# Hybrid layer: stick-breaking attention, gated delta rule, convolutional feed-forward, paged decode

A Trainium2 kernel in Tile, and a series of changes to it. Each change is traced through the code, then its result is given.

Weight products stream through `weights` on the sync queue, are split into a high and a low `F32R` part, and accumulate in the two `mm` PSUM tiles with three matmul terms per chunk. Generator chains on named lanes (`sb`, `inv`, `gdn0` and `gdn1` among them) trace the attention, block-inverse and delta-rule steps; only the front chain of a lane advances, either when the clock reaches the lane's due time or when `drain` runs it to the end. `mmq` and `trq` place chain matmuls behind the last product matmul through `issue_after`. Paged decode gathers keys and values with indirect DMAs, and per-head results pass through DRAM tiles such as `qd_`, `ed` and `mixd`. The framework derives the semaphores from tile accesses, while the trace order of first writes and last reads decides whether a pool's slots come free.

## The kernel

This version passes the check below. Parts that the changes do not touch are left out, as marked.

~~~python
import collections
import contextlib
import numpy as np
import concourse.bass as bass
import concourse.tile as tile
from concourse import mybir
F32 = mybir.dt.float32
F32R = mybir.dt.float32r
I32 = mybir.dt.int32
AF = mybir.ActivationFunctionType
ALU = mybir.AluOpType
AX = mybir.AxisListType
PSUM = bass.MemoryType.PSUM
DRAM = bass.MemoryType.DRAM
P = 128
D = 2048
T = 512
B = 8
TOK = T + B
HALF = TOK // 2
H = 8
HD = 128
KC = D // P
FF = 5504
FC = FF // P
FGROUPS = [9, 9, 9, 8, 8]
PAST = 2048
PAGE = 128
NPAGE = PAST // PAGE
DC = 4
NDC = HD // DC
SCALE = HD ** -0.5
EPS = 1e-6
NEG = -1e30
LATE = 30000
WB = (2, 2, 3)
VSPLIT = 4
AFTER = 2
MXB = 7
KK = 9.0
G_Q, G_KT, G_V, G_P, G_S, G_O = 9.0, 2.6, 19.5, 3.2, 3.2, 8.0
S_Z, S_Z2, S_L, S_PI, S_E, S_N = 1.9, 1.95, 11.0, 2.6, 4.5, 3.2
I_L = 3.2
SBC = 5
EARLY = 3000
PPT = 12
SQ = [4]
PARTS = [[0, 1, 2, 3] + list(range(8, 16)), [4, 5, 6, 7]]
CST = ["ident", "upper", "tri", "carry", "mbias", "seld", "selg", "maskb", "ra", "rb"]
CSTW = [128, 128, 128, 128, 128, 32, 64, 8, 128, 128]
CSTO = {n: sum(CSTW[:i]) for i, n in enumerate(CST)}
VEC = ["attn", "ffn", "ple", "final", "sbn", "gdnn", "sbb", "sbbd", "alog", "dt", "alogp", "dtp", "gcw", "fcw"]
VECW = [16, 16, 16, 16, 1, 1, 8, 2, 8, 8, 1, 1, 96, 129]
VECO = {n: sum(VECW[:i]) for i, n in enumerate(VEC)}
# ... lines 55 to 76 left out
def program(tc, i, o):
    nc = tc.nc
    V, S, G, PE = nc.vector, nc.scalar, nc.gpsimd, nc.tensor
    stack = {"left": [], "right": []}
    def pool(name, bufs, side="left", **kw):
        p = tc.tile_pool(name=name, bufs=bufs, side=side, reuse_waits="tile", **kw)
        e = p.__enter__()
        stack[side].append(p)
        return e
    def close(side="left", n=1):
        for _ in range(n):
            stack[side].pop().__exit__(None, None, None)
    dram = tc.tile_pool(name="scr", bufs=1, space=DRAM)
    dp = dram.__enter__()
    mp = pool("mm", 2, space=PSUM)
    ps_pool = pool("ps", 1, space=PSUM)
    cp = pool("cst", 1)
    ap_ = pool("act", 1)
    wp = pool("wts", 3)
    tp = pool("start", 2)
    def mmt(name):
        return mp.tile([P, 2, 512], F32, name=name, tag="mm")
    def pst(name, tag="ps", bufs=1):
        return ps_pool.tile([P, 512], F32, name=name, tag=tag, bufs=bufs)
    flip = [0]
    def psr(name):
        flip[0] ^= 1
        return pst(name, f"rec{flip[0]}")
    cst = cp.tile([P, sum(CSTW)], F32, name="cst")
    vec = cp.tile([P, sum(VECW)], F32, name="vec")
    eps = cp.tile([P, 1], F32, name="eps")
    epsq = cp.tile([P, 1], F32, name="epsq")
    zero = cp.tile([P, 1], F32, name="zero")
    warm = cp.tile([P, 1], F32, name="warm")
    ones = cp.tile([P, P], F32, name="ones")
    slowr = cp.tile([P, P], F32R, name="slowr")
    def C(n):
        return ones if n == "ones" else cst[:, CSTO[n]:CSTO[n] + CSTW[CST.index(n)]]
    def VC(n, k=0, w=1):
        return vec[:, VECO[n] + k:VECO[n] + k + w]
# ... lines 117 to 120 left out
    def pv(t):
        return t[:, :, 0:256]
    def sv(t):
        return t[:, :, 256:260]
    def two(t):
        return t.rearrange("p (a c) -> p a c", a=2)
    def n4(t):
        return t.rearrange("p (n c) -> p n c", n=4)
    def q260(t):
        return t.rearrange("p (a c) -> p a c", a=2)
    class later:
        def __init__(self, by):
            self.by = by
        def __enter__(self):
            tc.cur_priority = tc.cur_priority + self.by
        def __exit__(self, *a):
            tc.cur_priority = tc.cur_priority - self.by
    def act_tiles(k):
        hi = ap_.tile([P, TOK], F32R, name=f"ah{k}")
        lo = ap_.tile([P, TOK], F32R, name=f"al{k}")
        return hi, lo
    def split_scaled(src, w, hi, lo):
        S.activation(hi, src, AF.Copy, scale=w)
        V.scalar_tensor_tensor(lo, src, w, hi.bitcast(F32), op0=ALU.mult, op1=ALU.subtract)
    def split(src, hi, lo):
        S.copy(hi, src)
        V.tensor_tensor(lo, src, hi.bitcast(F32), op=ALU.subtract)
    lanes = {}
    clock = [0.0]
    last_mm = [None]
    def spawn(lane, chain):
        lanes.setdefault(lane, [0.0, collections.deque()])[1].append(chain)
    def advance(lane):
        try:
            lane[0] = clock[0] + next(lane[1][0])
        except StopIteration:
            lane[1].popleft()
    def tick(us):
        clock[0] += us
        for lane in lanes.values():
            while lane[1] and lane[0] <= clock[0]:
                advance(lane)
    def drain(*names):
        for n in names:
            while n in lanes and lanes[n][1]:
                advance(lanes[n])
    def mmq(out, lhsT, rhs, start=True, stop=True):
        with tc.issue_after(last_mm[0]):
            return PE.matmul(out, lhsT=lhsT, rhs=rhs, start=start, stop=stop)
    def trq(out, x):
        with tc.issue_after(last_mm[0]):
            return PE.transpose(out, x, C("ident"))
    def load_logexp():
        return S.add_instruction(mybir.InstLoadActFuncSet(name=nc.get_next_instruction_name(), act_func_set_id=6,
                                                          engine=mybir.EngineType.Activation, ins=[], outs=[]))
    evacs = []
    last_wl = [None]
    def weights(src, n, cols=P, after=None, eng=None, pool=None):
        w = wp.tile([P, 8, P], F32, name="w", bufs=WB[0])[:, :n, :cols]
        wh = (pool or wp).tile([P, 8, P], F32R, name="wh", bufs=4 if pool else WB[1])[:, :n, :cols]
        wl = wp.tile([P, 8, P], F32R, name="wl", bufs=WB[2])[:, :n, :cols]
        nc.sync.dma_start(w, src)
        with contextlib.ExitStack() as st:
            if after is not None:
                st.enter_context(tc.issue_after(after))
            S.copy(wh, w)
        last_wl[0] = (eng or V).tensor_tensor(wl, w, wh.bitcast(F32), op=ALU.subtract).ins
        return wh, wl
    def products(srcs, units, acts, cols=P, eng=None, pool=None):
        pss = [mmt("mm") for _ in srcs]
        nk = len(acts)
        after = evacs[-2] if len(evacs) > 2 else None
        k = 0
        for u in units:
            ws = [weights(src[:, k:k + u], u, cols, after, eng, pool) for src in srcs]
            for kk in range(u):
                for ps, w in zip(pss, ws):
# ... lines 198 to 200 left out
        return pss
    def mm3(ps, wh, wl, act, first, last):
        hi, lo = act
        for n, (a, b) in enumerate(((wh, hi), (wh, lo), (wl, hi))):
            for hf in range(2):
                last_mm[0] = PE.matmul(ps[:, hf, 0:HALF], lhsT=a, rhs=b[:, hf * HALF:(hf + 1) * HALF],
                                       start=(first and n == 0), stop=(last and n == 2)).ins
    def product(src, units, acts, cols=P):
        return products([src], units, acts, cols)[0]
    def add_square(acc, src, first):
        if first:
            S.activation(acc, src, AF.Square)
        else:
            t = tp.tile([P, TOK], F32, name="sqt", bufs=SQ[0])
            S.activation(t, src, AF.Square)
            V.tensor_tensor(acc, acc, t, op=ALU.add)
    def rstd_of(parts, rp):
        v = tp.tile([P, TOK], F32, name="var", bufs=1)
        r = rp.tile([P, TOK], F32, name="rb", bufs=1)
        t = tp.tile([P, TOK], F32, name="sd", bufs=1)
# ... lines 221 to 232 left out
    acc = tp.tile([P, TOK], F32, name="acc", bufs=1)
    ppd = [dp.tile([P, TOK], F32, name=f"ppd{m}") for m in range(KC)]
    p_act = []
    def load_p(k):
        xr = tp.tile([P, TOK], F32, name="pr")
        nc.sync.dma_start(xr, i["p"][k])
        hi = tp.tile([P, TOK], F32R, name=f"ph{k}", bufs=1)
        lo = tp.tile([P, TOK], F32R, name=f"pl{k}", bufs=1)
        split(xr, hi, lo)
        p_act.append((hi, lo))
    xrs, sqs = [], [acc]
    def load_x(n):
        for k in range(len(xrs), len(xrs) + n):
            xr = tp.tile([P, TOK], F32, name=f"xr{k}", bufs=1)
# ... lines 247 to 251 left out
            else:
                t = tp.tile([P, TOK], F32, name=f"sq{k}", bufs=1)
                S.activation(t, xr, AF.Square)
                sqs.append(t)
            xrs.append(xr)
    def w_pp(j, lo=0, hi=8):
        return weights(i["w_pp"][j][:, lo:hi], hi - lo, eng=G if j else V)
    ppts = []
    def project(m, wh, wl, c):
# ... lines 261 to 263 left out
        t = tp.tile([P, TOK], F32, name="ppt", bufs=PPT)
# ... lines 265 to 289 left out
    slow = tp.tile([P, P], F32, name="slow", bufs=1)
# ... lines 291 to 307 left out
    rstd = [None]
    def w_in(m):
        return product(i["w_in"][m], (8, 8), x_act)
    first = products([i["w_in"][0], i["w_in"][1]], (8, 8), x_act, eng=G, pool=tp)
# ... lines 312 to 317 left out
    qs = [dpool.tile([P, 4, B], F32, name=f"qs{g}") for g in range(2)]
    ks = dpool.tile([P, H, B], F32, name="ks")
    vs = dpool.tile([P, H, B], F32, name="vs")
    mix_s = [cp.tile([P, w, B], F32, name=f"mix_s{w}_{j}") for j, w in enumerate((4, 4, 8))]
    mixd = [dp.tile([P, T], F32, name=f"mixd{k}") for k in range(2 * H)]
    pt = dpool.tile([P, 4], I32, name="pt")
    idx = dpool.tile([P, 2, NDC, 4], I32, name="idx")
# ... lines 325 to 329 left out
    def gather(src, g, dc):
        t = dpool.tile([P, 4, DC * PAGE], F32, name="kv", bufs=2)
        for pg in range(4):
            G.indirect_dma_start(out=t[:, pg], out_offset=None, in_=src,
                                 in_offset=bass.IndirectOffsetOnAxis(ap=idx[:, g, dc, pg:pg + 1], axis=0))
        return t.rearrange("p g (d t) -> p g d t", d=DC)
    def pstd(name):
        return pst(name, "dec")
    a2s = [None, None]
    def decode_k(g):
        if True:
            with later(-EARLY):
                qr = dpool.tile([P, P], F32, name="qr")
                V.tensor_copy(qr.rearrange("d (b h r) -> d b h r", b=B, h=4),
                              qs[g].rearrange("d h b -> d b h").unsqueeze(3).broadcast_to([P, B, 4, 4]))
                pq = pstd("pq")
                PE.transpose(pq[:, :P], qr, C("ident"))
                qd = dpool.tile([P, P], F32, name="qd")
                S.copy(qd, pq[:, :P])
            a2 = [dpool.tile([P, 4, PAGE], F32, name=f"dacc{j}") for j in range(2)]
            for dc in range(NDC):
                with later(LATE):
                    kt = gather(i["ck"], g, dc)
                    for d in range(DC):
                        dd = dc * DC + d
                        if dd < 2:
                            V.tensor_scalar(a2[dd], kt[:, :, d], qd[:, dd:dd + 1], None, op0=ALU.mult)
                        else:
                            V.scalar_tensor_tensor(a2[dd % 2], kt[:, :, d], qd[:, dd:dd + 1], a2[dd % 2],
                                                   op0=ALU.mult, op1=ALU.add)
            s, t1 = [x.rearrange("p a b -> p (a b)") for x in a2]
            V.tensor_tensor(s, s, t1, op=ALU.add)
            S.activation(s, s, AF.Identity, bias=VC("sbbd", g), scale=SCALE)
            S.activation(t1, s, AF.Abs)
            S.activation(t1, t1, AF.Exp, scale=-1.0)
            S.activation(t1, t1, AF.Ln, bias=1.0)
            V.scalar_tensor_tensor(t1, s, 0.0, t1, op0=ALU.max, op1=ALU.add)
            inc = dpool.tile([P, 8 * PAGE], F32, name="inc", tag="junk")[:, :T]
            V.tensor_tensor_scan(inc, t1, zero.broadcast_to([P, T]), 0.0, op0=ALU.add, op1=ALU.add)
            pc = pstd("pc")
            PE.matmul(pc[:, :1], lhsT=C("carry"), rhs=inc[:, T - 1:T], start=True, stop=True)
            nb = dpool.tile([P, 1], F32, name="nb")
            V.tensor_scalar(nb, pc[:, :1], -1.0, None, op0=ALU.mult)
            V.tensor_tensor(s, s, inc, op=ALU.subtract)
            S.activation(s, s, AF.Exp, bias=nb)
            a2s[g] = n4(s)
    ovs = [None, None]
    def decode_v(g, lo=0, hi=NDC):
        if True:
            if lo == 0:
                ovs[g] = dpool.tile([P, P], F32, name="ov")
            A, ov = a2s[g], ovs[g]
            for dc in range(lo, hi):
                with later(LATE):
                    vt = gather(i["cv"], g, dc)
                    for d in range(DC):
                        junk = n4(dpool.tile([P, 8 * PAGE], F32, name="junk")[:, :4 * PAGE])
                        V.scalar_tensor_tensor(junk, vt[:, :, d], 1.0, A, op0=ALU.mult, op1=ALU.mult,
                                               accum_out=ov[:, dc * DC + d:dc * DC + d + 1])
            if hi < NDC:
                return
            po = pstd("po")
            PE.matmul(po[:, :32], lhsT=ov, rhs=C("seld"), start=True, stop=True)
            of = dpool.tile([P, 32], F32, name="os")
            S.copy(of, po[:, :32])
            sq = dpool.tile([P, 32], F32, name="sqs")
            S.activation(sq, of, AF.Square)
            pn = pstd("pn")
            PE.matmul(pn[:, :32], lhsT=C("ones"), rhs=sq, start=True, stop=True)
            S.activation(sq, pn[:, :32], AF.Ln, bias=eps, scale=1.0 / HD)
            S.activation(sq, sq, AF.Exp, scale=-0.5)
            V.scalar_tensor_tensor(mix_s[g].rearrange("p h b -> p (h b)"), of, VC("sbn"), sq, op0=ALU.mult, op1=ALU.mult)
    OFF = [0, 512, 896, 1152]
    def evac_nat(ps, nat, smp):
        e = S.copy(two(nat), pv(ps))
        evacs.append(e.ins)
        S.copy(smp.rearrange("p (a b) -> p a b", a=2), sv(ps))
        return e
    last_evac = [None]
    qd_ = [dp.tile([P, T], F32, name=f"qd{h}") for h in range(H)]
    for h in range(H):
        ps = first[h] if h < 2 else w_in(h)
        q = hpool.tile([P, T], F32, name="q", bufs=3)
        evac_nat(ps, q, qs[h // 4][:, h % 4])
        nc.sync.dma_start(qd_[h], q)
    wab = hpool.tile([P, KC, 16], F32, name="wab")
    nc.sync.dma_start(wab, i["w_ab"])
    wabs = hpool.tile([P, KC, 32], F32R, name="wabs")
    S.copy(wabs[:, :, 0:16], wab)
    V.tensor_tensor(wabs[:, :, 16:32], wab, wabs[:, :, 0:16].bitcast(F32), op=ALU.subtract)
    ps = mmt("mm")
    for k in range(KC):
        for j, w in ((0, 32), (1, 16)):
            for hf in range(2):
                PE.matmul(ps[:w, hf, 0:HALF], lhsT=wabs[:, k, 0:w], rhs=x_act[k][j][:, hf * HALF:(hf + 1) * HALF],
                          start=(k + j == 0), stop=(k == KC - 1 and j == 1))
    ab = hpool.tile([P, TOK], F32, name="ab")[:32]
    S.copy(q260(ab), ps[:32, :, 0:HALF])
    abs_ = dpool.tile([32, 8], F32, name="abs")
# ... lines 429 to 433 left out
    abt = dpool.tile([P, 4, 2, 16], F32, name="abt")
    S.copy(abt.rearrange("p n a h -> p (n a h)"), pab[:, :P])
    V.tensor_tensor(abt[:, :, 0], abt[:, :, 0], abt[:, :, 1], op=ALU.add)
    def gates(a_in, b_in, alog, dt, shape, nm):
        g = dpool.tile([P] + shape, F32, name=f"{nm}g")
        be = dpool.tile([P] + shape, F32, name=f"{nm}b")
        t = dpool.tile([P] + shape, F32, name=f"{nm}t")
        ea = dpool.tile([P] + shape, F32, name=f"{nm}e")
# ... lines 442 to 458 left out
    eg = dpool.tile([P, 3, 4, 8], F32, name="eg")
    S.activation(eg.rearrange("p a n h -> p (a n h)"), pg[:, :96], AF.Exp)
    neg = dpool.tile([P, 4, 8], F32, name="neg")
    V.tensor_scalar(neg, eg[:, 0], -1.0, None, op0=ALU.mult)
    decode_k(0)
    close()
    sbp = pool("sb", 1, "right")
    hpool = pool("gdnk", 1)
    ipool = pool("inv", 1)
    ed = [dp.tile([P, T], F32, name=f"ed{h}") for h in range(H)]
    Es = []
    gs = [hpool.tile([P, 4, H], F32R, name=f"gs{j}") for j in range(2)]
    split(gt, *gs)
    def decays(h):
        mgs = []
        for j in range(2):
            mg = hpool.tile([P, T], F32R, name=f"mg{j}")
            if j:
                for n in range(4):
                    S.activation(n4(mg)[:, n], C("upper"), AF.Copy, scale=gs[1].bitcast(F32)[:, n, h:h + 1])
            else:
                V.tensor_tensor(n4(mg), C("upper").unsqueeze(1).broadcast_to([P, 4, P]),
                                gs[0].bitcast(F32)[:, :, h].unsqueeze(2).broadcast_to([P, 4, P]), op=ALU.mult)
            mgs.append(mg)
        yield 3.0
        pd = psr("pd")
        for j in range(2):
            mmq(pd, slowr, mgs[j], j == 0, j == 1)
        E = hpool.tile([P, T], F32, name="E", bufs=3)
        S.activation(E, pd, AF.Exp)
        V.tensor_tensor(n4(E), n4(E), C("upper").unsqueeze(1).broadcast_to([P, 4, P]), op=ALU.mult)
        nc.sync.dma_start(ed[h], E)
        Es.append(E)
    for h in range(2):
        spawn("d", decays(h))
    drain("d")
    ghist = dpool.tile([P, 24, B, 3], F32, name="ghist")
    nc.sync.dma_start(ghist, i["gconv"])
    gcp = dpool.tile([P, 24, 3], F32, name="gcp")
    cs = dpool.tile([P, 3, B, H], F32, name="cs")
    def conv(ps, rs, cw, hist, width, nm):
        hw = width - 1
        cb = tp.tile([P, hw + T + B * width], F32, name=f"cb{nm}")
        samp = cb[:, hw + T:].rearrange("p (b f) -> p b f", f=width)
        G.memset(cb[:, 0:hw], 0.0)
        cur = samp[:, :, hw].rearrange("p (a b) -> p a b", a=2)
        if rs is None:
            evacs.append(S.copy(two(cb[:, hw:hw + T]), pv(ps)).ins)
            S.copy(cur, sv(ps))
        else:
            V.tensor_tensor(two(cb[:, hw:hw + T]), pv(ps), pv(q260(rs)), op=ALU.mult)
            V.tensor_tensor(cur, sv(ps), sv(q260(rs)), op=ALU.mult)
        S.copy(samp[:, :, 0:hw], hist)
        L = T + B * width
        y = tp.tile([P, L], F32, name=f"y{nm}")
        S.activation(y, cb[:, 0:L], AF.Copy, scale=cw[:, 0:1])
        for j in range(1, width):
            V.scalar_tensor_tensor(y, cb[:, j:j + L], cw[:, j:j + 1], y, op0=ALU.mult, op1=ALU.add)
        return cb, samp, y, y[:, T:].rearrange("p (b f) -> p b f", f=width)[:, :, width - 1]
    def gdn_conv(part, h, nm, cpool):
        m = part * H + h
        ps = w_in(24 + m)
        cb, samp, y, ys = conv(ps, None, VC("gcw", 4 * m, 4), ghist[:, m], 4, "g")
        S.copy(gcp[:, m], cb[:, T:T + 3])
        S.copy(ghist[:, m], samp[:, :, 1:4])
        c = cpool.tile([P, T], F32, name=nm, bufs=1 if nm == "gv" else 2)
        S.activation(c, y[:, 0:T], AF.Silu)
        S.activation(cs[:, part, :, h], ys, AF.Silu)
        return c
    def square_sums(c):
        sq = dpool.tile([P, T], F32, name="sqn", tag="sqh")
        S.activation(sq, c, AF.Square)
        pn = pst("pn")
        for n in range(4):
            mmq(pn[:, n:n + 1], sq[:, P * n:P * n + P], C("ones")[:, 0:1])
        return pn[:, 0:4]
    zs = dpool.tile([P, H, B], F32, name="zs")
    kd = [dp.tile([P, T], F32, name=f"kd{h}") for h in range(H)]
    ld = [dp.tile([P, 8, P], F32, name=f"ld{h}") for h in range(H // 2)]
    blk = ipool.tile([P, 32, 32], F32, name="blk", tag="i0")
    ssk = dpool.tile([P, 4, H], F32, name="ssk")
    bk = dpool.tile([P, 4, H], F32, name="bk")
    def k_chain(h, k, t0):
# ... lines 542 to 547 left out
        jk = hpool.tile([P, 4, P], F32, name="jk")
# ... lines 549 to 552 left out
        L = hpool.tile([P, T], F32, name="L", bufs=2)
# ... lines 554 to 560 left out
    for h in range(H):
        if h + 2 < H:
            spawn("d", decays(h + 2))
        spawn("k", k_chain(h, gdn_conv(1, h, "gk", hpool), clock[0]))
    drain("d", "k")
    X = ipool.tile([P, 32, 32], F32, name="X", tag="i1")
    XT = ipool.tile([P, 32, 32], F32, name="XT", tag="i2")
    tb = ipool.tile([P, 256], F32, name="tb", tag="i3")
# ... lines 569 to 577 left out
    with tc.issue_after(last.ins):
        decode_v(0, 0, AFTER)
    decode_v(0, AFTER)
    decode_k(1)
    decode_v(1, 0, VSPLIT)
    V.tensor_copy(XT, X.rearrange("p r c -> p c r"))
    xd = dp.tile([P, 32, 32], F32, name="xd")
    xtd = dp.tile([P, 32, 32], F32, name="xtd")
    nc.sync.dma_start(xd, X)
    nc.sync.dma_start(xtd, XT)
    close(n=2)
    qpool = pool("gdnq", 1)
    ipool = pool("inv2", 1)
    M = ipool.tile([P, 2, 8, 64], F32, name="mlow")
    zt1 = ipool.tile([P, 8, 128], F32, name="zt1")
    ZF, T1 = zt1[:, :, 0:64], zt1[:, :, 64:128]
    TT = ipool.tile([P, 8, P], F32, name="TT")
    for t in (M, zt1, TT):
        G.memset(t, 0.0)
    def four(nm, f, alloc=None):
        ps = (alloc or pst)(nm)
        for n in range(4):
            f(n4(ps)[:, n], n)
        return ps
    td = [dp.tile([P, 8, P], F32, name=f"td{h}") for h in range(H // 2)]
    def invert(hp):
        M32, M64, Z2 = M[:, 0], M[0:64, 1], M[64:128, 1]
        for j in range(4):
            a, b = 32 * j, 32 * j + 32
            src = slice(32 * j + 8 * hp, 32 * j + 8 * hp + 8)
            c = a % 64
            nc.sync.dma_start(T1[a:b, :, c:c + 32], xd[src].rearrange("n r c -> r n c"))
            nc.sync.dma_start(TT[a:b, :, a:b], xtd[src].rearrange("n r c -> r n c"))
        lh = ld[hp]
        for a in (0, 64):
            nc.sync.dma_start(M32[a:a + 32, :, a // 2:a // 2 + 32], lh[a:a + 32, :, a + 32:a + 64])
        nc.sync.dma_start(M64, lh[0:64, :, 64:128])
        def level(nm, lhsT, rhs, w, rows=P):
            ps = pst(nm, "rec1")
            for n in range(8):
                mmq(ps[:rows, w * n:w * n + w], lhsT(n), rhs(n))
            return ps[:, :8 * w].rearrange("p (n c) -> p n c", n=8)
        yield I_L
        pz = level("pz1", lambda n: M32[:, n], lambda n: T1[:, n, 0:32], 32, 64)
        for a in (0, 32):
            V.tensor_copy(ZF[2 * a + 32:2 * a + 64, :, a:a + 32], pz[a:a + 32])
        yield I_L
        pp = level("pp", lambda n: TT[:, n, 0:64], lambda n: ZF[:, n, 0:32], 32, 64)
        V.tensor_scalar(T1[32:64, :, 0:32], pp[32:64], -1.0, None, op0=ALU.mult)
        yield I_L
        pt_ = level("ppt", lambda n: ZF[:, n], lambda n: TT[:, n].rearrange("p (a b c) -> p a b c", a=2, b=2)[:, :, 1], 64, 64)
        for a in (0, 32):
            V.tensor_scalar(TT[2 * a:2 * a + 32, :, 2 * a + 32:2 * a + 64], pt_[a:a + 32, :, a:a + 32], -1.0, None, op0=ALU.mult)
        yield I_L
        pz = level("pz2", lambda n: M64[:, n], lambda n: T1[0:64, n], 64, 64)
        S.copy(Z2, pz[0:64])
        yield I_L
        pq = level("pq2", lambda n: Z2[:, n], lambda n: TT[64:128, n, 64:128], 64, 64)
        V.tensor_scalar(TT[0:64, :, 64:128], pq[0:64], -1.0, None, op0=ALU.mult)
        nc.sync.dma_start(td[hp], TT)
    def gate_z(h):
        pz = w_in(48 + h)
        zt = qpool.tile([P, T], F32, name="zt", bufs=2)
        evacs.append(S.activation(two(zt), pv(pz), AF.Silu).ins)
        S.activation(zs[:, h].rearrange("p (a b) -> p a b", a=2), sv(pz), AF.Silu)
        return zt
    def psb(name):
        flip[0] ^= 1
        return pst(name, ("ps", "rec0")[flip[0]])
    def head_norm(po, w, dst):
        osb = sbp.tile([P, 640], F32, name="osb")[:, :T]
        S.copy(osb, po)
        sq = dpool.tile([P, T], F32, name="sqh")
        S.activation(sq, po, AF.Square)
        yield S_N
        pn = psb("pn")
        mmq(pn, C("ones"), sq)
        S.activation(sq, pn, AF.Ln, bias=eps, scale=1.0 / HD)
        S.activation(sq, sq, AF.Exp, scale=-0.5)
        V.scalar_tensor_tensor(osb, osb, w, sq, op0=ALU.mult, op1=ALU.mult)
        nc.sync.dma_start(dst, osb)
    def sb_head(h):
        qT = sbp.tile([P, T], F32, name="q", bufs=2)
        nc.sync.dma_start(qT, qd_[h])
        ps = w_in(H + h)
        kT = sbp.tile([P, T], F32, name="kT", bufs=2)
        evac_nat(ps, kT, ks[:, h])
        nc.sync.dma_start(o["kp"][h], kT)
        vT = sbp.tile([P, T], F32, name="vT")
        spawn("sb", sb_chain(h, qT, kT, vT, clock[0]))
        ps = w_in(2 * H + h)
        last_evac[0] = evac_nat(ps, vT, vs[:, h])
        nc.sync.dma_start(o["vp"][h], vT)
    def sb_chain(h, qT, kT, vT, t0):
        if h == 4:
            drain("gdn0")
        mb = sbp.tile([P, P], F32, name="mb")
        S.activation(mb, C("mbias"), AF.Identity, bias=VC("sbb", h))
        z = sbp.tile([P, 1280], F32, name="z")
        for j in range(4):
            w = T - P * j
            if j % 2 == 0:
                yield S_Z2 if j else max(0.0, t0 + S_Z - clock[0])
            pz = psb("pz")
            mmq(pz[:, :w], kT[:, P * j:P * j + P], qT[:, P * j:])
            V.scalar_tensor_tensor(z[:, OFF[j]:OFF[j] + P], pz[:, :P], SCALE, mb, op0=ALU.mult, op1=ALU.add)
            if j < 3:
                S.activation(z[:, OFF[j] + P:OFF[j] + w], pz[:, P:w], AF.Identity, bias=VC("sbb", h), scale=SCALE)
        l = sbp.tile([P, 1280], F32, name="l")
        ab = S.activation(l, z, AF.Abs)
        if h in (0, 4):
            with tc.issue_after(ab.ins):
                ab = load_logexp()
        with tc.issue_after(ab.ins):
            S.activation(l, l, AF.Exp, scale=-1.0)
        S.activation(l, l, AF.Ln, bias=1.0)
        V.scalar_tensor_tensor(l, z, 0.0, l, op0=ALU.max, op1=ALU.add)
        sm = sbp.tile([P, 640], F32, name="sm", tag="osb")
        s1, s0 = sm[:, 0:256], sm[:, 256:640]
        S.copy(s1[:, 0:P], l[:, OFF[2]:OFF[2] + P])
        S.copy(s0[:, 0:P], l[:, OFF[1]:OFF[1] + P])
        V.tensor_tensor(s1[:, P:], l[:, OFF[2] + P:OFF[2] + 256], l[:, OFF[3]:], op=ALU.add)
        V.tensor_tensor(s0[:, P:], l[:, OFF[1] + P:OFF[1] + 384], s1, op=ALU.add)
        rest = [s0, s1, l[:, OFF[3]:]]
        yield max(S_L, t0 + 10.4 + S_Z - clock[0])
        pvt = psb("pvt")
        for j in range(4):
            trq(pvt[:, P * j:P * j + P], vT[:, P * j:P * j + P])
        v = sbp.tile([P, T], F32, name="vtok")
        S.copy(v, pvt)
        for j in (3, 2, 1, 0):
            w = T - P * j
            lj = l[:, OFF[j]:OFF[j] + w]
            if j % 2:
                yield S_PI
            pi = psb("pi")
            mmq(pi[:, :w], C("tri"), lj, True, j == 3)
            if j < 3:
                mmq(pi[:, P:w], C("ones"), rest[j], False, True)
            zj = z[:, OFF[j]:OFF[j] + w]
            V.tensor_tensor(zj, zj, pi[:, :w], op=ALU.subtract)
        S.activation(z, z, AF.Exp)
        yield S_E
        po = psb("po")
        for j in range(4):
            w = T - P * j
            mmq(po[:, P * j:], v[:, P * j:P * j + P], z[:, OFF[j]:OFF[j] + w], j == 0, j == 3)
        yield from head_norm(po, VC("sbn"), mixd[h])
    for h in range(4):
        sb_head(h)
        if h == 0:
            with tc.issue_after(last_evac[0].ins):
                S.activation(ssk, ssk, AF.Ln, bias=eps)
                S.activation(ssk, ssk, AF.Exp, scale=0.5)
        spawn("inv", invert(h))
    def rsqrt4(pl, x):
        seed = pl.tile([P, 4], I32, name="seed")
        y = pl.tile([P, 4], F32, name="rs")
        t = pl.tile([P, 4], F32, name="rt")
        V.tensor_scalar(seed, x.bitcast(I32), 1, None, op0=ALU.logical_shift_right)
        V.tensor_scalar(seed, seed, -1, 0x5F3759DF, op0=ALU.mult, op1=ALU.add)
        g = seed.bitcast(F32)
        for n in range(3):
            V.tensor_tensor(t, g, g, op=ALU.mult)
            V.scalar_tensor_tensor(t, t, -0.5, x, op0=ALU.mult, op1=ALU.mult)
            V.scalar_tensor_tensor(y, t, 1.5, g, op0=ALU.add, op1=ALU.mult)
            g = y
        return y
    hpools = []
    def gdn_head(h):
        q = gdn_conv(0, h, "gq", qpool)
        t0 = clock[0]
        if h == 0:
            drain("inv")
            close()
            hpools.append(pool("gdnh", 1))
        vz = []
        spawn(f"gdn{h % 2}", gdn_chain(h, q, vz, t0))
        vz.append(gdn_conv(2, h, "gv", qpool))
        vz.append(gate_z(h))
    def gdn_chain(h, q, vz, t0):
        hpool = hpools[0]
        k = qpool.tile([P, T], F32, name="krl", bufs=2)
        E = qpool.tile([P, T], F32, name="erl", bufs=2)
        nc.sync.dma_start(k, kd[h])
        nc.sync.dma_start(E, ed[h])
        TT = qpool.tile([P, 4, P], F32, name="trl", bufs=2)
        nc.sync.dma_start(TT, td[h // 2][:, 4 * (h % 2):4 * (h % 2) + 4])
        yield max(4.0, t0 + G_Q - clock[0])
        eq = hpool.tile([P, 4], F32, name="eq", bufs=2)
        V.tensor_scalar(eq, square_sums(q), HD * EPS, HD * EPS * EPS, op0=ALU.mult, op1=ALU.add)
        def sl(t, n):
            return t[:, P * n:P * n + P]
        yield G_KT
        pqk = four("pqk", lambda d, n: mmq(d, sl(k, n), sl(q, n)))
        AT = E
        V.tensor_tensor(AT, pqk, E, op=ALU.mult)
        yield G_KT
        pkt = four("pkt", lambda d, n: trq(d, sl(k, n)))
        kt = hpool.tile([P, 4, P], F32, name="kt", bufs=2)
        V.tensor_tensor(kt, n4(pkt), eg[:, 1, :, h].unsqueeze(2).broadcast_to([P, 4, P]), op=ALU.mult)
        yield max(G_KT, t0 + G_V - clock[0])
        v = vz[0]
        pvt = four("pvt", lambda d, n: trq(d, sl(v, n)))
        vt = hpool.tile([P, 4, P], F32, name="vt", bufs=2)
        V.tensor_tensor(vt, n4(pvt), ssk[:, :, h].unsqueeze(2).broadcast_to([P, 4, P]), op=ALU.mult)
        O = vt
        par = h % 2
        if par == 0:
            drain("sb")
        St = None
        for n in range(4):
            pr = pst("pr", f"rec{par}")
            if n:
                yield G_S
                mmq(pr[:, 0:P], sl(k, n), St)
                mmq(pr[:, P:2 * P], sl(q, n), St)
                R = hpool.tile([P, P], F32, name=f"R{par}")
                V.scalar_tensor_tensor(R, pr[:, 0:P], neg[:, n, h:h + 1], vt[:, n], op0=ALU.mult, op1=ALU.add)
                qS = hpool.tile([P, P], F32, name=f"qS{par}")
                S.activation(qS, pr[:, P:2 * P], AF.Copy, scale=eg[:, 0, n, h:h + 1])
            else:
                R = vt[:, 0]
            yield G_P
            mmq(pr[:, 0:P], TT[:, n], R)
            vn = hpool.tile([P, P], F32, name=f"vn{par}")
            S.activation(vn, pr[:, 0:P], AF.Copy, scale=bk[:, n, h:h + 1])
            yield G_P
            mmq(pr[:, 2 * P:3 * P], kt[:, n], vn)
            mmq(pr[:, 3 * P:4 * P], sl(AT, n), vn)
            S2 = hpool.tile([P, P], F32, name=f"St{par}", bufs=2)
            if n:
                V.scalar_tensor_tensor(S2, St, eg[:, 2, n, h:h + 1], pr[:, 2 * P:3 * P], op0=ALU.mult, op1=ALU.add)
                V.tensor_tensor(O[:, n], pr[:, 3 * P:4 * P], qS, op=ALU.add)
            else:
                V.tensor_copy(S2, pr[:, 2 * P:3 * P])
                V.tensor_copy(O[:, n], pr[:, 3 * P:4 * P])
            St = S2
        nc.sync.dma_start(o["recp"][h], St)
        ss = hpool.tile([P, 4], F32, name="ss")
        jk = hpool.tile([P, P], F32, name=f"R{par}")
        for n in range(4):
            S.activation(jk, O[:, n], AF.Square, accum_out=ss[:, n:n + 1])
        V.scalar_tensor_tensor(ss, ss, 1.0 / HD, eq, op0=ALU.mult, op1=ALU.add)
        rs = rsqrt4(hpool, ss)
        V.tensor_tensor(O, O, rs.unsqueeze(2).broadcast_to([P, 4, P]), op=ALU.mult)
        yield G_O
        zt = vz[1]
        pot = four("pot", lambda d, n: trq(d, O[:, n]), lambda nm: pst(nm, f"rec{par}"))
        mo = zt
        V.scalar_tensor_tensor(mo, pot, VC("gdnn"), zt, op0=ALU.mult, op1=ALU.mult)
        nc.sync.dma_start(mixd[H + h], mo)
    for h in range(H):
        gdn_head(h)
    nc.sync.dma_start(o["gcp"], gcp)
    nc.sync.dma_start(o["gcs"], ghist)
    def delta_decode():
        cf = cs.rearrange("p a b h -> p a (b h)")
        sq = dpool.tile([P, 2, 64], F32, name="sqd")
# ... lines 837 to 843 left out
        rep = dpool.tile([P, 8 * PAGE], F32, name="rep", tag="junk")[:, :3 * P].rearrange("p (a r c) -> p a r c", a=3, r=2)
# ... lines 845 to 848 left out
        qkv = dpool.tile([P, 3, P], F32, name="qkv")
        S.copy(qkv.rearrange("p a d -> p (a d)"), pr[:, :3 * P])
        qp, kp, vpf = qkv[:, 0], qkv[:, 1], qkv[:, 2]
        vp = dpool.tile([P, 64], F32, name="vp")
# ... lines 853 to 855 left out
        abp = dpool.tile([P, 2], F32, name="abp")
        j8 = dpool.tile([P, 8], F32, name="j8")
        for a, nm in enumerate(("ra", "rb")):
            PE.matmul(pab2[:, 8 * a:8 * a + 8], lhsT=C(nm)[:32], rhs=abs_, start=True, stop=True)
        for a in range(2):
            V.scalar_tensor_tensor(j8, pab2[:, 8 * a:8 * a + 8], 1.0, C("maskb"), op0=ALU.mult, op1=ALU.mult,
# ... lines 862 to 864 left out
        egd = dpool.tile([P, 1], F32, name="egd")
        S.activation(egd, gd, AF.Exp)
        def state(c):
            t = dpool.tile([P, 2, 1024], F32, name="st", tag="kv", bufs=2)
            nc.sync.dma_start(t.rearrange("p a c -> p (a c)"), i["rec"][:, c * 2048:c * 2048 + 2048])
            return t
        sqk = dpool.tile([P, 2, 64], F32, name="sqk")
        with later(LATE):
            for c in range(4):
                t = state(c)
                for a in range(2):
                    ch = c * 2 + a
                    s3 = t[:, a].rearrange("p (k v) -> p k v", v=64)
                    for w, vecp in enumerate((qp, kp)):
                        tmp = dpool.tile([P, 8 * PAGE], F32, name="gtmp", tag="junk").rearrange("p (k v) -> p k v", k=16)
                        V.tensor_tensor(tmp, s3, vecp[:, 16 * ch:16 * ch + 16].unsqueeze(2).broadcast_to([P, 16, 64]), op=ALU.mult)
                        part = sqk[:, w] if ch == 0 else dpool.tile([P, 64], F32, name="dpart")
# ... lines 882 to 885 left out
        vnw = dpool.tile([P, 64], F32, name="vnw")
        V.tensor_tensor(vnw, vp, sqk[:, 1], op=ALU.subtract)
        V.tensor_scalar(vnw, vnw, bd, None, op0=ALU.mult)
        qk = dpool.tile([P, 1], F32, name="qk")
        jq = dpool.tile([P, P], F32, name="jq", tag="qr")
        V.scalar_tensor_tensor(jq, qp, 1.0, kp, op0=ALU.mult, op1=ALU.mult, accum_out=qk)
        of = dpool.tile([P, P], F32, name="of", tag="qd")
# ... lines 893 to 898 left out
        og = dpool.tile([P, 64], F32, name="og")
        S.copy(og, po[:, :64])
        sq2 = dpool.tile([P, 64], F32, name="sq2")
# ... lines 902 to 909 left out
    def delta_update(kp, vnw, egd, state):
        for c in range(4):
            t = state(c)
            for a in range(2):
                ch = c * 2 + a
                s3 = t[:, a].rearrange("p (k v) -> p k v", v=64)
                tmp = dpool.tile([P, 8 * PAGE], F32, name="gtmp", tag="junk").rearrange("p (k v) -> p k v", k=16)
                V.tensor_tensor(tmp, kp[:, 16 * ch:16 * ch + 16].unsqueeze(2).broadcast_to([P, 16, 64]),
                                vnw.unsqueeze(1).broadcast_to([P, 16, 64]), op=ALU.mult)
                V.scalar_tensor_tensor(s3, s3, egd, tmp, op0=ALU.mult, op1=ALU.add)
            nc.sync.dma_start(o["recs"][:, c * 2048:c * 2048 + 2048], t.rearrange("p a c -> p (a c)"))
    dd = delta_decode()
    decode_v(1, VSPLIT)
    for h in range(4, H):
        sb_head(h)
        if h == SBC:
# ... lines 926 to 929 left out
            NRES = 9
            hres = [fpool.tile([P, TOK], F32, name=f"h{m}") for m in range(NRES)]
    nc.sync.dma_start(o["ks"], ks)
    nc.sync.dma_start(o["vs"], vs)
    for part in range(2):
# ... lines 935 to 937 left out
        for k in PARTS[part]:
            if part:
                xr = tp.tile([P, 547], F32, name="mx", tag="cbg")[:, :TOK]
            else:
                xr = mpool.tile([P, TOK], F32, name="mx", bufs=MXB)
# ... lines 943 to 947 left out
        if part == 0:
            close()
            fpool2 = pool("res2", 1)
            hres += [fpool2.tile([P, TOK], F32, name=f"h{m}") for m in range(NRES, KC)]
        for m in range(KC):
# ... lines 953 to 955 left out
            else:
                xr = tp.tile([P, 544], F32, name="xr", tag="yg")[:, :TOK]
# ... lines 958 to 960 left out
    def norm_act(wname):
        acts = []
        acc = npool.tile([P, TOK], F32, name="acc")
        for k in range(KC):
            hi, lo = act_tiles(k)
            split_scaled(hres[k], VC(wname, k), hi, lo)
            acts.append((hi, lo))
        for k in range(KC):
            add_square(acc, hres[k], k == 0)
        return acts, acc
# ... lines 971 to 976 left out
    fhist = gpool.tile([P, FC, B, 2], F32, name="fhist")
    nc.sync.dma_start(fhist, i["fconv"])
    fcp = gpool.tile([P, FC, 2], F32, name="fcp")
    fcs = gpool.tile([P, FC, B, 2], F32, name="fcs")
    f0 = 0
    for gsz in FGROUPS:
        g_act = []
        for c in range(gsz):
# ... lines 985 to 991 left out
            sl_ = tp.tile([P, TOK], F32, name="sl")
# ... lines 993 to 997 left out
            hi = gpool.tile([P, TOK], F32R, name=f"gh{c}")
            lo = gpool.tile([P, TOK], F32R, name=f"gl{c}")
# ... lines 1000 to 1013 left out
    accf = gpool.tile([P, TOK], F32, name="accf")
    def ple_gate(m, ps, c, t, pp):
        h = hres[m][:, c]
        wide = len(ps.shape) > 2
        V.tensor_tensor(q260(t) if wide else t, ps, q260(rstd[0]) if wide else rstd[0][:, c], op=ALU.mult)
        sg = S.activation(t, t, AF.Sigmoid)
        V.tensor_tensor(t, t, pp[:, c], op=ALU.mult)
        V.tensor_tensor(h, h, t, op=ALU.add)
        return sg
    def ple_in(m):
        pp = tp.tile([P, TOK], F32, name="pp", bufs=3)
        nc.sync.dma_start(pp, ppd[m])
        return pp
    full = slice(0, TOK)
    for m in range(KC - 2):
# ... lines 1029 to 1031 left out
        ple_gate(m, ps[:, :, 0:HALF], full, tp.tile([P, TOK], F32, name="pg"), ple_in(m))
# ... lines 1033 to 1036 left out
    for m in tail:
        for u in range(2):
            w = wp.tile([P, 8, P], F32, name="w", bufs=WB[0])
            wh = gpool.tile([P, 8, P], F32R, name=f"th{m}_{u}")
            wl = gpool.tile([P, 8, P], F32R, name=f"tl{m}_{u}")
# ... lines 1042 to 1046 left out
    def final_norm(hf, sqs):
# ... lines 1048 to 1052 left out
        v = gpool.tile([P, HALF], F32, name="fv")
        r = gpool.tile([P, HALF], F32, name=f"fr{hf}")
        t = gpool.tile([P, HALF], F32, name="ft")
# ... lines 1056 to 1060 left out
        for m in range(0, KC, 2):
            y = gpool.tile([P, 2, HALF], F32, name="y", bufs=7)
# ... lines 1063 to 1067 left out
    for hf in range(2):
        c = slice(hf * HALF, (hf + 1) * HALF)
        for j, m in enumerate(tail):
# ... lines 1071 to 1080 left out
            sg = ple_gate(m, ps, c, tp.tile([P, TOK], F32, name="pg")[:, 0:HALF], pps[j])
            sq = tp.tile([P, TOK], F32, name="sqt")[:, 0:HALF]
# ... lines 1083 to 1095 left out
    def halves(p, s):
        return f(np.concatenate([p[0][:256], s[:4, 0], p[0][256:], s[4:, 0]], axis=0).T.reshape(-1, P, TOK))
    def wl(w):
        k, m = w.shape
        return f(w.reshape(k // P, P, m // P, P).transpose(2, 1, 0, 3))
# ... lines 1101 to 1143 left out
OUTS = {"y": [KC, P, TOK], "kp": [H, P, T], "vp": [H, P, T], "ks": [P, H, B], "vs": [P, H, B], "gcp": [P, 24, 3],
# ... lines 1145 to 1159 left out
def kernel(**inputs):
# ... lines 1161 to 1165 left out
    for n, a in lay.items():
        arrays[f"in_{n}"] = a
        ins[n] = nc.dram_tensor(f"in_{n}", a.shape, mybir.dt.from_np(a.dtype), kind="ExternalInput").ap()
    for n, s in OUTS.items():
        outs[n] = nc.dram_tensor(f"out_{n}", s, F32, kind="ExternalOutput").ap()
# ... lines 1171 to 1175 left out
~~~

## The check

Each version is built for the chip and then run in the instruction-level simulator with its race detector on. The run must end, and the outputs must be finite and agree with the reference within bounds. A version can fail by a data race (a PSUM bank conflict among them), a semaphore race, a deadlock, NaN or inf, wrong values, a read of memory that it has not written, or a refusal by the build. The simulator fills memory that was never written with NaN and refuses most reads of bytes that still belong to an earlier tile. Tile gives a tile its slot at its first write; tiles of one tag take their slots in the order in which the code first writes them, while other ready work may be reordered; a deadlock over slots is found when the kernel is built.

## Change 1, to the kernel above

~~~diff
--- before.py
+++ after.py
@@ -39,9 +39,11 @@
 MXB = 7
 KK = 9.0
 G_Q, G_KT, G_V, G_P, G_S, G_O = 9.0, 2.6, 19.5, 3.2, 3.2, 8.0
-S_Z, S_Z2, S_L, S_PI, S_E, S_N = 1.9, 1.95, 11.0, 2.6, 4.5, 3.2
+S_Z, S_Z2, S_L, S_PI, S_E, S_N = 2.6, 2.6, 11.0, 2.6, 4.5, 3.2
 I_L = 3.2
 SBC = 5
+LSET = ()
+IH = 1
 EARLY = 3000
 PPT = 12
 SQ = [4]
@@ -164,6 +166,10 @@
         for n in names:
             while n in lanes and lanes[n][1]:
                 advance(lanes[n])
+    done = set()
+    def until(lane, mark):
+        while mark[1] >= 0 and mark not in done and lane in lanes and lanes[lane][1]:
+            advance(lanes[lane])
     def mmq(out, lhsT, rhs, start=True, stop=True):
         with tc.issue_after(last_mm[0]):
             return PE.matmul(out, lhsT=lhsT, rhs=rhs, start=start, stop=stop)
@@ -407,11 +413,11 @@
         return e
     last_evac = [None]
     qd_ = [dp.tile([P, T], F32, name=f"qd{h}") for h in range(H)]
-    for h in range(H):
-        ps = first[h] if h < 2 else w_in(h)
-        q = hpool.tile([P, T], F32, name="q", bufs=3)
+    def queries(h, ps, q):
         evac_nat(ps, q, qs[h // 4][:, h % 4])
         nc.sync.dma_start(qd_[h], q)
+    for h in range(4):
+        queries(h, first[h] if h < 2 else w_in(h), hpool.tile([P, T], F32, name="q", bufs=3))
     wab = hpool.tile([P, KC, 16], F32, name="wab")
     nc.sync.dma_start(wab, i["w_ab"])
     wabs = hpool.tile([P, KC, 32], F32R, name="wabs")
@@ -521,6 +527,10 @@
         cb, samp, y, ys = conv(ps, None, VC("gcw", 4 * m, 4), ghist[:, m], 4, "g")
         S.copy(gcp[:, m], cb[:, T:T + 3])
         S.copy(ghist[:, m], samp[:, :, 1:4])
+        if nm == "gv":
+            until(f"gdn{(h - 1) % 2}", ("gv", h - 1))
+        if nm == "gq":
+            until(f"gdn{h % 2}", ("end", h - 2))
         c = cpool.tile([P, T], F32, name=nm, bufs=1 if nm == "gv" else 2)
         S.activation(c, y[:, 0:T], AF.Silu)
         S.activation(cs[:, part, :, h], ys, AF.Silu)
@@ -637,6 +647,7 @@
         nc.sync.dma_start(td[hp], TT)
     def gate_z(h):
         pz = w_in(48 + h)
+        until(f"gdn{h % 2}", ("end", h - 2))
         zt = qpool.tile([P, T], F32, name="zt", bufs=2)
         evacs.append(S.activation(two(zt), pv(pz), AF.Silu).ins)
         S.activation(zs[:, h].rearrange("p (a b) -> p a b", a=2), sv(pz), AF.Silu)
@@ -657,12 +668,14 @@
         V.scalar_tensor_tensor(osb, osb, w, sq, op0=ALU.mult, op1=ALU.mult)
         nc.sync.dma_start(dst, osb)
     def sb_head(h):
+        until("sb", ("z", h - 1))
         qT = sbp.tile([P, T], F32, name="q", bufs=2)
         nc.sync.dma_start(qT, qd_[h])
         ps = w_in(H + h)
         kT = sbp.tile([P, T], F32, name="kT", bufs=2)
         evac_nat(ps, kT, ks[:, h])
         nc.sync.dma_start(o["kp"][h], kT)
+        until("sb", ("v", h - 1))
         vT = sbp.tile([P, T], F32, name="vT")
         spawn("sb", sb_chain(h, qT, kT, vT, clock[0]))
         ps = w_in(2 * H + h)
@@ -683,9 +696,10 @@
             V.scalar_tensor_tensor(z[:, OFF[j]:OFF[j] + P], pz[:, :P], SCALE, mb, op0=ALU.mult, op1=ALU.add)
             if j < 3:
                 S.activation(z[:, OFF[j] + P:OFF[j] + w], pz[:, P:w], AF.Identity, bias=VC("sbb", h), scale=SCALE)
+        done.add(("z", h))
         l = sbp.tile([P, 1280], F32, name="l")
         ab = S.activation(l, z, AF.Abs)
-        if h in (0, 4):
+        if h in LSET:
             with tc.issue_after(ab.ins):
                 ab = load_logexp()
         with tc.issue_after(ab.ins):
@@ -705,6 +719,7 @@
             trq(pvt[:, P * j:P * j + P], vT[:, P * j:P * j + P])
         v = sbp.tile([P, T], F32, name="vtok")
         S.copy(v, pvt)
+        done.add(("v", h))
         for j in (3, 2, 1, 0):
             w = T - P * j
             lj = l[:, OFF[j]:OFF[j] + w]
@@ -724,12 +739,21 @@
             mmq(po[:, P * j:], v[:, P * j:P * j + P], z[:, OFF[j]:OFF[j] + w], j == 0, j == 3)
         yield from head_norm(po, VC("sbn"), mixd[h])
     for h in range(4):
+        queries(4 + h, w_in(4 + h), sbp.tile([P, T], F32, name="q", bufs=2))
         sb_head(h)
         if h == 0:
             with tc.issue_after(last_evac[0].ins):
                 S.activation(ssk, ssk, AF.Ln, bias=eps)
                 S.activation(ssk, ssk, AF.Exp, scale=0.5)
-        spawn("inv", invert(h))
+        if h == IH:
+            for hp in range(4):
+                spawn(f"inv{hp % 2}", invert(hp))
+    decode_k(1)
+    decode_v(1, 0, VSPLIT)
+    drain("inv0", "inv1")
+    close()
+    qpool = pool("gdnq", 1)
+    hpool = pool("gdnh", 1)
     def rsqrt4(pl, x):
         seed = pl.tile([P, 4], I32, name="seed")
         y = pl.tile([P, 4], F32, name="rs")
@@ -743,20 +767,14 @@
             V.scalar_tensor_tensor(y, t, 1.5, g, op0=ALU.add, op1=ALU.mult)
             g = y
         return y
-    hpools = []
     def gdn_head(h):
         q = gdn_conv(0, h, "gq", qpool)
         t0 = clock[0]
-        if h == 0:
-            drain("inv")
-            close()
-            hpools.append(pool("gdnh", 1))
         vz = []
         spawn(f"gdn{h % 2}", gdn_chain(h, q, vz, t0))
         vz.append(gdn_conv(2, h, "gv", qpool))
         vz.append(gate_z(h))
     def gdn_chain(h, q, vz, t0):
-        hpool = hpools[0]
         k = qpool.tile([P, T], F32, name="krl", bufs=2)
         E = qpool.tile([P, T], F32, name="erl", bufs=2)
         nc.sync.dma_start(k, kd[h])
@@ -764,6 +782,8 @@
         TT = qpool.tile([P, 4, P], F32, name="trl", bufs=2)
         nc.sync.dma_start(TT, td[h // 2][:, 4 * (h % 2):4 * (h % 2) + 4])
         yield max(4.0, t0 + G_Q - clock[0])
+        if h == 0:
+            drain("sb")
         eq = hpool.tile([P, 4], F32, name="eq", bufs=2)
         V.tensor_scalar(eq, square_sums(q), HD * EPS, HD * EPS * EPS, op0=ALU.mult, op1=ALU.add)
         def sl(t, n):
@@ -779,12 +799,11 @@
         yield max(G_KT, t0 + G_V - clock[0])
         v = vz[0]
         pvt = four("pvt", lambda d, n: trq(d, sl(v, n)))
+        done.add(("gv", h))
         vt = hpool.tile([P, 4, P], F32, name="vt", bufs=2)
         V.tensor_tensor(vt, n4(pvt), ssk[:, :, h].unsqueeze(2).broadcast_to([P, 4, P]), op=ALU.mult)
         O = vt
         par = h % 2
-        if par == 0:
-            drain("sb")
         St = None
         for n in range(4):
             pr = pst("pr", f"rec{par}")
@@ -827,6 +846,7 @@
         mo = zt
         V.scalar_tensor_tensor(mo, pot, VC("gdnn"), zt, op0=ALU.mult, op1=ALU.mult)
         nc.sync.dma_start(mixd[H + h], mo)
+        done.add(("end", h))
     for h in range(H):
         gdn_head(h)
     nc.sync.dma_start(o["gcp"], gcp)
~~~

The change adds `until` and its marks, moves four `queries` into the first `sb_head` loop, spawns `invert` on two lanes, and adds `decode_k(1)`, `decode_v(1, 0, VSPLIT)` and pool openings after that loop. Two things are to be checked: whether every `decode_k(1)` call follows all writes of `qs[1]`, and whether `invert` chains on `inv0` and `inv1` never overwrite each other's `M`, `zt1` and `TT`.

`qs[1]` is written only by `evac_nat(ps, q, qs[h // 4][:, h % 4])` with h from 4 to 7. The first query loop now runs `for h in range(4)`, so `h // 4` is 0 throughout and only `qs[0]` fills. The four writes of `qs[1]` come from `queries(4 + h, ...)` inside the `sb_head` loop. The diff adds a `decode_k(1)` after that loop but leaves the one that follows `decode_v(0, AFTER)`, well before it.

That earlier call copies `qs[g].rearrange("d h b -> d b h")` into `qr`, reading all four head columns with none of them written. The bytes under `qs1` still belong to an earlier tile, and the simulator refuses the read.

The second place holds a second fault. There is one set of `M`, `zt1` and `TT`. Lanes `inv0` and `inv1` both start at time 0.0, so the tick that starts `invert(0)` also starts `invert(1)`. The second chain's DMAs overwrite the first chain's blocks while it waits on `yield I_L`, and `td[0]` would get wrong inverses. The chains are spawned in the `sb_head` loop, after the early `decode_k(1)`, so the read of `qs1` is met first.

Verdict: it reads memory that it has not written, or goes out of bounds.

Result: the version read memory that it had not written, or went out of bounds.

~~~text
RuntimeError: Attempt to read data for sbuf tensor qs1_820 (id: 132) accessed memory that's potentially conflicting with
  - xr11_316 (line 252, 
~~~

## Change 2, to the kernel above

~~~diff
--- before.py
+++ after.py
@@ -42,6 +42,8 @@
 S_Z, S_Z2, S_L, S_PI, S_E, S_N = 1.9, 1.95, 11.0, 2.6, 4.5, 3.2
 I_L = 3.2
 SBC = 5
+LSET = ()
+IH = 1
 EARLY = 3000
 PPT = 12
 SQ = [4]
@@ -407,11 +409,11 @@
         return e
     last_evac = [None]
     qd_ = [dp.tile([P, T], F32, name=f"qd{h}") for h in range(H)]
-    for h in range(H):
-        ps = first[h] if h < 2 else w_in(h)
-        q = hpool.tile([P, T], F32, name="q", bufs=3)
+    def queries(h, ps, q):
         evac_nat(ps, q, qs[h // 4][:, h % 4])
         nc.sync.dma_start(qd_[h], q)
+    for h in range(4):
+        queries(h, first[h] if h < 2 else w_in(h), hpool.tile([P, T], F32, name="q", bufs=3))
     wab = hpool.tile([P, KC, 16], F32, name="wab")
     nc.sync.dma_start(wab, i["w_ab"])
     wabs = hpool.tile([P, KC, 32], F32R, name="wabs")
@@ -578,22 +580,21 @@
     with tc.issue_after(last.ins):
         decode_v(0, 0, AFTER)
     decode_v(0, AFTER)
-    decode_k(1)
-    decode_v(1, 0, VSPLIT)
     V.tensor_copy(XT, X.rearrange("p r c -> p c r"))
     xd = dp.tile([P, 32, 32], F32, name="xd")
     xtd = dp.tile([P, 32, 32], F32, name="xtd")
     nc.sync.dma_start(xd, X)
     nc.sync.dma_start(xtd, XT)
     close(n=2)
-    qpool = pool("gdnq", 1)
     ipool = pool("inv2", 1)
-    M = ipool.tile([P, 2, 8, 64], F32, name="mlow")
-    zt1 = ipool.tile([P, 8, 128], F32, name="zt1")
-    ZF, T1 = zt1[:, :, 0:64], zt1[:, :, 64:128]
-    TT = ipool.tile([P, 8, P], F32, name="TT")
-    for t in (M, zt1, TT):
-        G.memset(t, 0.0)
+    isets = []
+    for n in range(2):
+        M = ipool.tile([P, 2, 8, 64], F32, name=f"mlow{n}")
+        zt1 = ipool.tile([P, 8, 128], F32, name=f"zt1{n}")
+        TT = ipool.tile([P, 8, P], F32, name=f"TT{n}")
+        for t in (M, zt1, TT):
+            G.memset(t, 0.0)
+        isets.append((M, zt1[:, :, 0:64], zt1[:, :, 64:128], TT))
     def four(nm, f, alloc=None):
         ps = (alloc or pst)(nm)
         for n in range(4):
@@ -601,6 +602,7 @@
         return ps
     td = [dp.tile([P, 8, P], F32, name=f"td{h}") for h in range(H // 2)]
     def invert(hp):
+        M, ZF, T1, TT = isets[hp % 2]
         M32, M64, Z2 = M[:, 0], M[0:64, 1], M[64:128, 1]
         for j in range(4):
             a, b = 32 * j, 32 * j + 32
@@ -685,7 +687,7 @@
                 S.activation(z[:, OFF[j] + P:OFF[j] + w], pz[:, P:w], AF.Identity, bias=VC("sbb", h), scale=SCALE)
         l = sbp.tile([P, 1280], F32, name="l")
         ab = S.activation(l, z, AF.Abs)
-        if h in (0, 4):
+        if h in LSET:
             with tc.issue_after(ab.ins):
                 ab = load_logexp()
         with tc.issue_after(ab.ins):
@@ -724,12 +726,21 @@
             mmq(po[:, P * j:], v[:, P * j:P * j + P], z[:, OFF[j]:OFF[j] + w], j == 0, j == 3)
         yield from head_norm(po, VC("sbn"), mixd[h])
     for h in range(4):
+        queries(4 + h, w_in(4 + h), sbp.tile([P, T], F32, name="q", bufs=2))
         sb_head(h)
         if h == 0:
             with tc.issue_after(last_evac[0].ins):
                 S.activation(ssk, ssk, AF.Ln, bias=eps)
                 S.activation(ssk, ssk, AF.Exp, scale=0.5)
-        spawn("inv", invert(h))
+        if h == IH:
+            for hp in range(4):
+                spawn(f"inv{hp % 2}", invert(hp))
+    decode_k(1)
+    decode_v(1, 0, VSPLIT)
+    drain("inv0", "inv1")
+    close()
+    qpool = pool("gdnq", 1)
+    hpool = pool("gdnh", 1)
     def rsqrt4(pl, x):
         seed = pl.tile([P, 4], I32, name="seed")
         y = pl.tile([P, 4], F32, name="rs")
@@ -743,20 +754,14 @@
             V.scalar_tensor_tensor(y, t, 1.5, g, op0=ALU.add, op1=ALU.mult)
             g = y
         return y
-    hpools = []
     def gdn_head(h):
         q = gdn_conv(0, h, "gq", qpool)
         t0 = clock[0]
-        if h == 0:
-            drain("inv")
-            close()
-            hpools.append(pool("gdnh", 1))
         vz = []
         spawn(f"gdn{h % 2}", gdn_chain(h, q, vz, t0))
         vz.append(gdn_conv(2, h, "gv", qpool))
         vz.append(gate_z(h))
     def gdn_chain(h, q, vz, t0):
-        hpool = hpools[0]
         k = qpool.tile([P, T], F32, name="krl", bufs=2)
         E = qpool.tile([P, T], F32, name="erl", bufs=2)
         nc.sync.dma_start(k, kd[h])
~~~

The change moves four `queries` and `decode_k(1)` later, runs `invert` on two lanes with two buffer sets, opens `gdnq` after them, and drops the `load_logexp` calls. Two things are to be checked: whether `sb_chain` reads each `qT` before the two `q` slots, now shared with `queries`, come round again, and whether `isets` gives overlapping `invert` chains separate `M`, `zt1` and `TT`.

Each pass of the loop takes two `q` tiles, one for `queries(4 + h, ...)` and then `qT`. With two slots, `qT` of head h+1 takes the slot of `qT` of head h. The readers of `qT` are the `pz` matmuls, due 1.9 after the spawn and 1.95 after that. Before the next `qT` come `w_in(2 * H + h)` and the next query product, and `t0 + 10.4 + S_Z` counts 10.4 for one product. A chain's delays sum to 27.75 against 31.2 for three products, so the lane is free at each spawn in this loop. The reads are therefore traced first, and a query tile is read only by its own DMA. The loop over heads 4 to 7 still takes one `q` tile a head, as in the kernel above.

`invert(hp)` takes `isets[hp % 2]` and runs on lane `inv{hp % 2}`. Only the front of a lane's deque advances, so chains 0 and 2 use the first set in turn and chains 1 and 3 the second. Chains that interleave hold different `M`, `zt1` and `TT`, and `drain("inv0", "inv1")` finishes all four before `close()`. The only `decode_k(1)` follows the fourth `queries`, so `qs[1]` is complete.

Verdict: it passes the check.

Result: the version passed the check.

## Change 3, on top of change 2

~~~diff
--- before.py
+++ after.py
@@ -39,7 +39,7 @@
 MXB = 7
 KK = 9.0
 G_Q, G_KT, G_V, G_P, G_S, G_O = 9.0, 2.6, 19.5, 3.2, 3.2, 8.0
-S_Z, S_Z2, S_L, S_PI, S_E, S_N = 1.9, 1.95, 11.0, 2.6, 4.5, 3.2
+S_Z, S_Z2, S_L, S_PI, S_E, S_N = 2.6, 2.6, 11.0, 2.6, 4.5, 3.2
 I_L = 3.2
 SBC = 5
 LSET = ()
@@ -166,6 +166,10 @@
         for n in names:
             while n in lanes and lanes[n][1]:
                 advance(lanes[n])
+    done = set()
+    def until(lane, mark):
+        while mark[1] >= 0 and mark not in done and lane in lanes and lanes[lane][1]:
+            advance(lanes[lane])
     def mmq(out, lhsT, rhs, start=True, stop=True):
         with tc.issue_after(last_mm[0]):
             return PE.matmul(out, lhsT=lhsT, rhs=rhs, start=start, stop=stop)
@@ -523,6 +527,10 @@
         cb, samp, y, ys = conv(ps, None, VC("gcw", 4 * m, 4), ghist[:, m], 4, "g")
         S.copy(gcp[:, m], cb[:, T:T + 3])
         S.copy(ghist[:, m], samp[:, :, 1:4])
+        if nm == "gv":
+            until(f"gdn{(h - 1) % 2}", ("gv", h - 1))
+        if nm == "gq":
+            until(f"gdn{h % 2}", ("end", h - 2))
         c = cpool.tile([P, T], F32, name=nm, bufs=1 if nm == "gv" else 2)
         S.activation(c, y[:, 0:T], AF.Silu)
         S.activation(cs[:, part, :, h], ys, AF.Silu)
@@ -639,6 +647,7 @@
         nc.sync.dma_start(td[hp], TT)
     def gate_z(h):
         pz = w_in(48 + h)
+        until(f"gdn{h % 2}", ("end", h - 2))
         zt = qpool.tile([P, T], F32, name="zt", bufs=2)
         evacs.append(S.activation(two(zt), pv(pz), AF.Silu).ins)
         S.activation(zs[:, h].rearrange("p (a b) -> p a b", a=2), sv(pz), AF.Silu)
@@ -659,12 +668,14 @@
         V.scalar_tensor_tensor(osb, osb, w, sq, op0=ALU.mult, op1=ALU.mult)
         nc.sync.dma_start(dst, osb)
     def sb_head(h):
+        until("sb", ("z", h - 1))
         qT = sbp.tile([P, T], F32, name="q", bufs=2)
         nc.sync.dma_start(qT, qd_[h])
         ps = w_in(H + h)
         kT = sbp.tile([P, T], F32, name="kT", bufs=2)
         evac_nat(ps, kT, ks[:, h])
         nc.sync.dma_start(o["kp"][h], kT)
+        until("sb", ("v", h - 1))
         vT = sbp.tile([P, T], F32, name="vT")
         spawn("sb", sb_chain(h, qT, kT, vT, clock[0]))
         ps = w_in(2 * H + h)
@@ -685,6 +696,7 @@
             V.scalar_tensor_tensor(z[:, OFF[j]:OFF[j] + P], pz[:, :P], SCALE, mb, op0=ALU.mult, op1=ALU.add)
             if j < 3:
                 S.activation(z[:, OFF[j] + P:OFF[j] + w], pz[:, P:w], AF.Identity, bias=VC("sbb", h), scale=SCALE)
+        done.add(("z", h))
         l = sbp.tile([P, 1280], F32, name="l")
         ab = S.activation(l, z, AF.Abs)
         if h in LSET:
@@ -707,6 +719,7 @@
             trq(pvt[:, P * j:P * j + P], vT[:, P * j:P * j + P])
         v = sbp.tile([P, T], F32, name="vtok")
         S.copy(v, pvt)
+        done.add(("v", h))
         for j in (3, 2, 1, 0):
             w = T - P * j
             lj = l[:, OFF[j]:OFF[j] + w]
@@ -769,6 +782,8 @@
         TT = qpool.tile([P, 4, P], F32, name="trl", bufs=2)
         nc.sync.dma_start(TT, td[h // 2][:, 4 * (h % 2):4 * (h % 2) + 4])
         yield max(4.0, t0 + G_Q - clock[0])
+        if h == 0:
+            drain("sb")
         eq = hpool.tile([P, 4], F32, name="eq", bufs=2)
         V.tensor_scalar(eq, square_sums(q), HD * EPS, HD * EPS * EPS, op0=ALU.mult, op1=ALU.add)
         def sl(t, n):
@@ -784,12 +799,11 @@
         yield max(G_KT, t0 + G_V - clock[0])
         v = vz[0]
         pvt = four("pvt", lambda d, n: trq(d, sl(v, n)))
+        done.add(("gv", h))
         vt = hpool.tile([P, 4, P], F32, name="vt", bufs=2)
         V.tensor_tensor(vt, n4(pvt), ssk[:, :, h].unsqueeze(2).broadcast_to([P, 4, P]), op=ALU.mult)
         O = vt
         par = h % 2
-        if par == 0:
-            drain("sb")
         St = None
         for n in range(4):
             pr = pst("pr", f"rec{par}")
@@ -832,6 +846,7 @@
         mo = zt
         V.scalar_tensor_tensor(mo, pot, VC("gdnn"), zt, op0=ALU.mult, op1=ALU.mult)
         nc.sync.dma_start(mixd[H + h], mo)
+        done.add(("end", h))
     for h in range(H):
         gdn_head(h)
     nc.sync.dma_start(o["gcp"], gcp)
~~~

The change adds `until` calls that advance a lane to a mark before certain tiles are taken, lengthens `S_Z` and `S_Z2`, and moves `drain("sb")` to the start of head 0's chain. Two things are to be checked: whether each `until` traces the old tile's readers before its slot is retaken, and whether the single drain keeps `sb_chain` and `gdn_chain` uses of `sqh` and `rec0` apart.

For a mark of head 0 or later, `until` stops only when the mark is in `done` or the lane holds no chain. `("z", h - 1)` is added after the last `pz`, so all reads of the previous `qT` and `kT` are traced. `("v", h - 1)` follows the `pvt` transposes of the single-slot `vT`. `("gv", h - 1)` follows the four transposes of the single-slot `gv`. `("end", h - 2)` follows the product into `mo`, which is `zt`, and the DMA out of it, so it is later than every use of `zt` and of `gq`. Each call precedes the new tile's first write, so none of these slots depends on the longer `S_Z`.

`head_norm` holds `sqh` across `yield S_N`; `square_sums` opens and finishes its tile within one step. Head 0's second step drains all four `sb` chains before its `square_sums`, and head 1's step falls due later. `sb_chain` at `h == 4` first empties `gdn0`, so no even head holds `rec0` across a yield. Head 7 uses `rec1`; its `square_sums` is due within 8.0 + 4.0 = 12.0 of its spawn, while head 4's `head_norm` opens at least 23.3 after a later spawn.

Verdict: it passes the check.

Result: the version passed the check.

## Change 4, on top of change 2

~~~diff
--- before.py
+++ after.py
@@ -580,6 +580,8 @@
     with tc.issue_after(last.ins):
         decode_v(0, 0, AFTER)
     decode_v(0, AFTER)
+    decode_k(1)
+    decode_v(1, 0, VSPLIT)
     V.tensor_copy(XT, X.rearrange("p r c -> p c r"))
     xd = dp.tile([P, 32, 32], F32, name="xd")
     xtd = dp.tile([P, 32, 32], F32, name="xtd")
~~~

The change adds calls of `decode_k(1)` and `decode_v(1, 0, VSPLIT)` before `XT` is copied, keeping the calls after the `sb_head` loop. Two things are to be checked: whether `qs[1]` is completely written before each `decode_k(1)` reads it, and whether running both calls twice leaves `a2s[1]` and `ovs[1]` on live tiles with complete contents.

`queries` writes `qs[h // 4][:, h % 4]`. The first loop passes h from 0 to 3, which fills only `qs[0]`. `qs[1]` gets its four head columns from `queries(4 + h, ...)`, one in each pass of the `sb_head` loop. The added `decode_k(1)` stands before `V.tensor_copy(XT, ...)`, ahead of `close(n=2)` and of that whole loop.

Its first instruction copies all of `qs[1]` into `qr`. At that point zero of the four columns have been written, and no dependency can move later writes in front of an earlier read. The bytes under `qs1` still belong to an earlier tile, so the simulator refuses the read.

The second place holds. The later `decode_k(1)` rebinds `a2s[1]` to new tiles computed from complete queries. The later `decode_v(1, 0, VSPLIT)` has `lo == 0`, so it makes a new `ovs[1]` and fills its columns 0 to 15; `decode_v(1, VSPLIT)` then fills columns 16 to 127. The early results are dropped, so a chip reading stale bytes there would still give right outputs; the fault is the read of unwritten memory that the check forbids.

Verdict: it reads memory that it has not written, or goes out of bounds.

Result: the version read memory that it had not written, or went out of bounds.

~~~text
RuntimeError: Attempt to read data for sbuf tensor qs1_820 (id: 132) accessed memory that's potentially conflicting with
  - xr11_316 (line 248, 
~~~

## Change 5, on top of change 3

~~~diff
--- before.py
+++ after.py
@@ -675,7 +675,6 @@
         kT = sbp.tile([P, T], F32, name="kT", bufs=2)
         evac_nat(ps, kT, ks[:, h])
         nc.sync.dma_start(o["kp"][h], kT)
-        until("sb", ("v", h - 1))
         vT = sbp.tile([P, T], F32, name="vT")
         spawn("sb", sb_chain(h, qT, kT, vT, clock[0]))
         ps = w_in(2 * H + h)
@@ -696,10 +695,9 @@
             V.scalar_tensor_tensor(z[:, OFF[j]:OFF[j] + P], pz[:, :P], SCALE, mb, op0=ALU.mult, op1=ALU.add)
             if j < 3:
                 S.activation(z[:, OFF[j] + P:OFF[j] + w], pz[:, P:w], AF.Identity, bias=VC("sbb", h), scale=SCALE)
-        done.add(("z", h))
         l = sbp.tile([P, 1280], F32, name="l")
         ab = S.activation(l, z, AF.Abs)
-        if h in LSET:
+        if h in (0, 4):
             with tc.issue_after(ab.ins):
                 ab = load_logexp()
         with tc.issue_after(ab.ins):
~~~

The change removes the `until` before `vT` and the statement that sets the `z` mark, keeps the `until` on that mark, and calls `load_logexp` for heads 0 and 4. Two things are to be checked: whether the remaining `until` ends with every reader of the previous `vT` traced, and whether each activation around `load_logexp` runs with a table set that holds its function.

The loop in `until` runs while the mark is missing from `done` and the lane holds a chain. With `done.add(("z", h))` gone, nothing adds a `z` mark, so for every h from 1 on `until("sb", ("z", h - 1))` ends only on an empty lane. There `sb_head` thus traces all earlier `sb` chains to their end, including the `pvt` transposes of the previous `vT`. `evac_nat(ps, vT, vs[:, h])` comes after that, so the single `vT` slot has no reader left to trace. Head 5's call runs chain 4, whose first step holds `drain("gdn0")`, to its end; the only `drain("sb")` in `gdn_chain` is at `h == 0`, long past, so no generator is re-entered.

For heads 0 and 4, `issue_after(ab.ins)` puts the load behind the `Abs`. `ab` is then rebound to the load, and the `Exp` stands behind it; the `Ln` reads the `Exp` result. The Trainium skill's page "ScalarE: Activation LUTs" says one set holds both exp and ln, abs and identity are in every set, and the back end puts a load before every activation that needs one. Every function therefore finds its table.

Verdict: it passes the check.

Result: the version passed the check.
